# A change to a kernel

A Trainium2 kernel in Tile. Each change is traced through the code before it is run; then its result is given, and at the end why.

## The inputs

From the reference program:

~~~python
D_MODEL = 2048
BATCH = 1
SEQ = 256
DEPTH = 2
HEAD_DIM = 128
N_HEADS_NA = 6
N_HEADS_DIL = 6
N_HEADS_MEM = 4
W_NA = N_HEADS_NA * HEAD_DIM
W_DIL = N_HEADS_DIL * HEAD_DIM
W_MEM = N_HEADS_MEM * HEAD_DIM
MIX_WIDTH = W_NA + W_DIL + W_MEM
IN_SPLITS = (W_NA,) * 4 + (W_DIL,) * 4 + (W_MEM,) * 2
IN_COLS = sum(IN_SPLITS)
N_MEM = 256
GRID_W = 64
NA_WIN_ROWS = 8
NA_WIN_COLS = 16
NA_QCOL_BLOCK = 16
NA_KCOL_BLOCK = 32
DIL_CONFIGS = ((128, 1), (512, 4), (2048, 16))
ROPE_THETA = 10000.0
EPS = 1e-6
NEG = -1e30
SCALE = HEAD_DIM ** -0.5
DEPTH_2 = 1
CHUNK = 64
Q_BLOCK = 128
SSM_WIDTH = 1024
SSM_GROUP = 16
SSM_GROUPS = SSM_WIDTH // SSM_GROUP
SSM_STATE = 64
ATTN_WIDTH = 1024
N_HEADS = 8
HEAD_DIM_2 = ATTN_WIDTH // N_HEADS // 2
V_DIM = 2 * HEAD_DIM_2
IN_WIDTH = SSM_WIDTH + 3 * ATTN_WIDTH + 2 * D_MODEL
_FF_RAW = -(-8 * D_MODEL // 3)
D_FF = -(-_FF_RAW // 256) * 256
N_BUCKETS = 32
MAX_DISTANCE = 128
RMS_EPS = 1e-6
SUBLN_EPS = 1e-5
_drawn_inputs = setup_inputs
def setup_inputs(seed=0):
    out = dict(first_inputs(seed))
    for name, value in second_inputs(seed + 1).items():
        if name != "x":
            out[name + "_2"] = value
    return out
def setup_inputs(seed=0):
    import zlib
    import numpy as np
    out = dict(_drawn_inputs(seed))
    spreads = {}
    factors = {'norm_g': 8.0,
     'na_rpb': 8.0,
     'mem_norm_g': 8.0,
     'norm1_w_2': 3.316,
     'lam_re_2': 64.0,
     'lam_im_2': 40.84,
     'log_step_2': 41.456,
     'ssm_b_re_2': 57.08,
     'ssm_b_im_2': 56.408,
     'ssm_c_re_2': 57.84,
     'ssm_c_im_2': 57.168,
     'b_glu_2': 31.977,
     'q_norm_w_2': 6.792,
     'k_norm_w_2': 6.297,
     'lambda_q1_2': 52.485,
     'lambda_k1_2': 22.852,
     'subln_w_2': 7.052,
     'norm2_w_2': 4.179,
     'lambda_q2_2': 8.0,
     'lambda_k2_2': 8.0}
    for name, (base, spread) in spreads.items():
        noise = np.random.default_rng([zlib.crc32(name.encode()), seed]).standard_normal(out[name].shape)
        drawn = base * np.exp(spread * noise) if base else spread * noise
        out[name] = __import__('jax').numpy.asarray(drawn.astype(out[name].dtype))
    for name, factor in factors.items():
        out[name] = (out[name] * factor).astype(out[name].dtype)
    return out
~~~

## The kernel

This version passes the check below. Parts that the changes do not touch are left out, as marked.

~~~python
import math
from collections import deque
from contextlib import ExitStack
import numpy as np
import concourse.bass as bass
import concourse.tile as tile
from concourse import mybir
from concourse.masks import make_identity
F32 = mybir.dt.float32
F32R = mybir.dt.float32r
AF = mybir.ActivationFunctionType
ALU = mybir.AluOpType
# ... lines 13 to 31 left out
class Bg:
    def __init__(self, width):
        self.width = width
        self.now = 0
        self.wait = deque()
        self.live = []
    def add(self, gen, now=False, delay=2):
        if now:
            self.live.append([self.now + delay, gen, 0])
        else:
            self.wait.append((self.now + delay, gen))
    def idle(self):
        return not self.live and not self.wait
    def step(self):
        self.now += 1
        while self.wait and sum(t[2] for t in self.live) < self.width:
            self.live.append([*self.wait.popleft(), 1])
        for t in list(self.live):
            if t[0] <= self.now:
                try:
                    t[0] = self.now + (next(t[1]) or 1)
                except StopIteration:
                    self.live.remove(t)
    def until(self, cond):
        while not cond():
            assert self.live or self.wait
            self.step()
class Split:
    def __init__(self, pool, n, tag):
# ... lines 61 to 68 stand in the diff
        self.src = [(w, j) for w in plan for j in range(w.shape[0])]
        self.loaded = deque()
        self.nload = 0
        self.nsplit = 0
        self.pieces = {}
    def load(self, upto):
        while self.nload < min(upto, len(self.src)):
            src, j = self.src[self.nload]
            w = self.wpool.tile([128, 2, 512], F32, tag="w", name="w")
            self.nc.sync.dma_start(out=w, in_=src[j])
            self.loaded.append(w)
            self.nload += 1
    def split(self, upto):
        nc = self.nc
        while self.nsplit < min(upto, len(self.src)):
# ... lines 84 to 91 left out
def build(tc, nc, A, out, upto=99):
    ctx = ExitStack()
    with ctx:
        ctx.enter_context(tc.manual_schedule())
        _build(ctx, tc, nc, A, out, upto)
def _build(ctx, tc, nc, A, out, upto):
    pool = lambda name, bufs=1, **k: ctx.enter_context(tc.tile_pool(name=name, bufs=bufs, **k))
    const = pool("const")
# ... lines 100 to 103 left out
    att_ps = pool("attps", 4, space=PSUM)
    stg_p = pool("stg", 4)
    head_p = pool("head", 2)
    sm_p = pool("small", 6)
    bias_p = pool("bias", 2)
    scratch = pool("scratch", 1, space=DRAM)
    bg = Bg(2)
    idn = const.tile([128, 128], F32, name="idn")
    make_identity(nc, idn)
    vec = const.tile([128, A["vecs"].shape[1]], F32, name="vec")
# ... lines 114 to 119 stand in the diff
    VN2 = vec[:, 64:80]
    wqk = const.tile([128, 1], F32, name="wqk")
    nc.vector.tensor_tensor(out=wqk, in0=vec[:, 80:81], in1=vec[:, 81:82], op=ALU.mult)
    nc.vector.tensor_scalar(out=wqk, in0=wqk, scalar1=0.125, scalar2=None, op0=ALU.mult)
    sub8 = const.tile([128, 1], F32, name="sub8")
    nc.vector.tensor_scalar(out=sub8, in0=vec[:, 82:83], scalar1=0.8, scalar2=None, op0=ALU.mult)
    plan = [A["w_mem"][l, c] for l in range(2) for c in range(2)]
    for l in range(2):
# ... lines 128 to 134 stand in the diff
    for a, b in HALVES:
        for c in range(a, b):
            plan += [A["w_gate"][c], A["w_up"][c]]
        plan += [A["w_down"][c, 2 * a:2 * b] for c in range(4)]
    st = Stream(nc, plan, wpool, spool)
    pos = [0]
    def att(shape):
        p = att_ps.tile([128, 512], F32, tag="att", name="att")
        n = int(np.prod(shape))
        names = " ".join("abc"[: len(shape)])
# ... lines 145 to 147 left out
    def linear(src, evac, nk=None):
        n = nk or len(src.hi)
        ps = lin_ps.tile([128, 2, 512], F32, tag="lin", name="lin")
        nkt = 2 * n
        for kt in range(nkt):
            g = kt // 2
            if kt % 2 == 0:
                bg.until(lambda: src.ready[g])
            i = pos[0] // 2
            st.split(i + 1 + AHEAD)
            hi, lo = st.pieces[i]
            j = pos[0] % 2
            for th in range(2):
                xh = src.hi[g][:, kt % 2, th * 128:(th + 1) * 128]
                xl = src.lo[g][:, kt % 2, th * 128:(th + 1) * 128]
                o = ps[:, th, :]
                nc.tensor.matmul(o, xh, hi[:, j, :], start=(kt == 0), stop=False)
                nc.tensor.matmul(o, xh, lo[:, j, :], start=False, stop=False)
                nc.tensor.matmul(o, xl, hi[:, j, :], start=False, stop=(kt == nkt - 1))
            pos[0] += 1
# ... lines 168 to 173 stand in the diff
        ps = att([2, 256])
        for k in range(2):
            for th in range(2):
                nc.tensor.transpose(ps[:, k, th * 128:(th + 1) * 128], src[k][th], idn)
        yield
        g = kts // 2
        hi, lo = dst.hi[g], dst.lo[g]
        if scale is None or isinstance(scale, float) or scale.shape[1] == 1:
            if scale is None:
                nc.scalar.copy(hi, ps)
# ... lines 184 to 197 left out
    def sumsq(src, ss, c):
        for th in range(2):
            junk = head_p.tile([128, 512], F32, tag="junk", name="junk")
            nc.scalar.activation(junk, src[:, th, :], AF.Square, accum_out=ss[:, th, c:c + 1])
    def prep(src, c, dst, scale, ss):
        if ss is not None:
            sumsq(src, ss, c)
            yield
        for h in range(2):
            yield from to_split(blocks(src, 2 * h), dst, 4 * c + 2 * h, scale)
    def rstd_of(ss, rs, n, eps):
        m = sm_p.tile([128, 2], F32, tag="ms", name="ms")
        nc.vector.reduce_sum(out=m, in_=ss, axis=AX.X)
        nc.vector.tensor_scalar(out=m, in0=m, scalar1=1.0 / n, scalar2=eps, op0=ALU.mult, op1=ALU.add)
        nc.gpsimd.tensor_tensor(out=rs, in0=m, in1=mhalf[:, 0:2], op=ALU.pow)
    x = [res.tile([128, 2, 512], F32, name=f"x{c}") for c in range(4)]
    hT = Split(res, 8, "hT")
    ss = res.tile([128, 2, 4], F32, name="ss")
    rs = res.tile([128, 2], F32, name="rs")
    rsh = res.tile([128, 2], F32, name="rsh")
    rsf = res.tile([128, 2], F32, name="rsf")
    ssf = res.tile([128, 2, 4], F32, name="ssf")
    a4 = res.tile([128, 2, 2, 32], F32, name="a4")
# ... lines 221 to 229 stand in the diff
    rsm = p1.tile([128, 2], F32, name="rsm")
    live, olive, glive = [0], [0], [0]
    def stage(n=512):
        bg.until(lambda: live[0] < 4)
        live[0] += 1
        return stg_p.tile([128, 2, n], F32, tag="stg", name="stg")
    def release():
        live[0] -= 1
    mem = [stage() for c in range(4)]
    for c in range(4):
        nc.sync.dma_start(out=mem[c], in_=A["mem"][c])
# ... lines 241 to 249 stand in the diff
        nc.sync.dma_start(out=fg, in_=A["final_g"][:, c * 512:(c + 1) * 512])
        sumsq(x[c], ssf, c)
        yield
        nc.gpsimd.tensor_tensor(out=x[c][:, 0, :], in0=x[c][:, 0, :], in1=fg, op=ALU.mult)
        nc.vector.tensor_tensor(out=x[c][:, 1, :], in0=x[c][:, 1, :], in1=fg, op=ALU.mult)
        yield 2
        yield from prep(x[c], c, hT, VN1, ss)
        if c == 3:
            rstd_of(ssf, rsf, D, EPS)
            m = sm_p.tile([128, 2], F32, tag="ms", name="ms1")
            nc.vector.reduce_sum(out=m, in_=ss, axis=AX.X)
            nc.vector.tensor_tensor(out=m, in0=m, in1=rsf, op=ALU.mult)
            nc.vector.tensor_tensor(out=m, in0=m, in1=rsf, op=ALU.mult)
            nc.vector.tensor_scalar(out=m, in0=m, scalar1=1.0 / D, scalar2=EPS, op0=ALU.mult, op1=ALU.add)
# ... lines 264 to 269 stand in the diff
            nc.sync.dma_start(out=x[c], in_=A["x"][c])
            yield 2
        yield 4
        for c in range(4):
            yield from prep(src[c], c, dst, scale, ss)
        task()
    def scaled(dst, ps, r):
        nc.scalar.activation(dst[:, 0, :], ps[:, 0, :], AF.Copy, scale=r[:, 0:1])
        nc.vector.tensor_scalar(out=dst[:, 1, :], in0=ps[:, 1, :], scalar1=r[:, 1:2], scalar2=None, op0=ALU.mult)
# ... lines 279 to 288 left out
    prep_pool = ExitStack()
    par = ssm_params(nc, tc, prep_pool, A, bg, scratch, head_p, att, idn, a4, stage, release)
    bg.add(par.tasks[0], now=True)
    bg.add(prep_all(x, hT, VNG[0], lambda: rstd_task(ss)), now=True)
    for t in par.tasks[1:]:
        bg.add(t)
    for l in range(2):
        def ev_mk(ps):
            t = stage()
            scaled(t, ps, rsm)
            bg.add(mk_task(l, t))
# ... lines 300 to 314 stand in the diff
            b = bias_p.tile([128, 2, 256], F32, tag="bias", name="bias")
            nc.sync.dma_start(out=b, in_=bias)
        qk = head_p.tile([128, 2, 256], F32, tag="qk", name="qk")
        ps = att([2, 256])
        for th in range(2):
            nc.tensor.transpose(ps[:, 0, th * 128:(th + 1) * 128], qs[:, th, :], idn)
        if kT is None:
            for th in range(2):
                nc.tensor.transpose(ps[:, 1, th * 128:(th + 1) * 128], ks[:, th, :], idn)
        yield
        if kT is None:
# ... lines 326 to 337 left out
        if b is not None:
# ... lines 339 to 342 left out
            for th in range(2):
                nc.scalar.activation(s[:, th, :], s[:, th, :], AF.Exp, bias=mx[:, th:th + 1], scale=-1.0, accum_out=sm[:, th:th + 1])
        else:
            nc.vector.tensor_reduce(out=mx, in_=ps, axis=AX.X, op=ALU.max, negate=True)
            for th in range(2):
                nc.scalar.activation(s[:, th, :], ps[:, th, :], AF.Exp, bias=mx[:, th:th + 1], scale=1.0, accum_out=sm[:, th:th + 1])
# ... lines 349 to 365 left out
        free()
        yield
    def rope(t, n):
        w = n * 128
        for th in range(2):
# ... lines 371 to 373 left out
            c = cos[:, th:th + 1, :].to_broadcast([128, 2 * n, 64])
            nc.gpsimd.tensor_tensor(out=t1[:, 0:w].rearrange("p (u d) -> p u d", d=64), in0=tt, in1=c, op=ALU.mult)
            for h in range(2):
                a = t[:, th, 0:w].rearrange("p (u h d) -> p u h d", h=2, d=64)
                b = t2[:, 0:w].rearrange("p (u h d) -> p u h d", h=2, d=64)
                sn = sin[:, th:th + 1, h * 64:(h + 1) * 64].to_broadcast([128, n, 64])
# ... lines 380 to 383 left out
    for l in range(2):
        S = {}
        O = {}
        def ev_stage(key, nrope=0):
            def ev(ps):
                t = stage()
                S[key] = [t, 0]
                scaled(t, ps, rs)
                if nrope:
                    bg.add(rope(t, nrope))
# ... lines 394 to 401 left out
        def unit(key, u):
            return S[key][0][:, :, u * 128:(u + 1) * 128]
        def cnt(g):
            O[g][1] += 1
        def new_o(g):
            bg.until(lambda: olive[0] < 2)
            olive[0] += 1
            t = o_p.tile([128, 2, 512], F32, tag="o", name="o")
            O[g] = [t, 0]
        def gate_task(g, kg, gt):
            while O[g][1] < 4:
# ... lines 413 to 419 stand in the diff
            glive[0] = 0
        def ev_gate(g, kg):
            def ev(ps):
                bg.until(lambda: not glive[0])
                glive[0] = 1
                gt = g_p.tile([128, 2, 512], F32, tag="gt", name="gt")
                for th in range(2):
# ... lines 427 to 433 stand in the diff
            scaled(t, ps, rs)
            S["MQ"] = [t, 0, 4]
            new_o("M")
            for h in range(4):
# ... lines 438 to 448 stand in the diff
                S[f"B{g}"].append(3)
                for i in range(2):
                    a = unit(f"A{g}", 2 * i), unit(f"A{g}", 2 * i + 1), unit(f"B{g}", 2 + i)
                    bias = A["nab"][l, HEADS1[4 * g + i][1]] if HEADS1[4 * g + i][0] == "na" else A["dlb"]
                    bg.add(attend(*a, O[g][0][:, :, i * 128:(i + 1) * 128], bias, None,
                                  lambda g=g: (use(f"A{g}", f"B{g}")(), cnt(g))))
            def ev_c(ps):
                ev_stage(f"C{g}", 2 * nr[1])(ps)
                S[f"C{g}"].append(2)
                for i in range(2, 4):
                    kq = f"B{g}" if i == 2 else f"C{g}"
                    a = unit(kq, 0), unit(kq, 1), unit(f"C{g}", i)
                    bias = A["nab"][l, HEADS1[4 * g + i][1]] if HEADS1[4 * g + i][0] == "na" else A["dlb"]
                    keys = ("B", "C") if i == 2 else ("C",)
# ... lines 463 to 472 stand in the diff
                if l == 0:
                    bg.add(prep(x[c], c, hT, VNG[1], ss))
                    if c == 3:
                        bg.add(iter_task(lambda: rstd_task(ss)))
                else:
                    bg.add(between(c))
            return ev
        for c in range(4):
            linear(yT, ev_out(c))
        yT.fresh()
    b1.close()
# ... lines 484 to 488 left out
    oy_p = right.enter_context(tc.tile_pool(name="oy", bufs=1, side="right"))
    OA = [oy_p.tile([128, 2, 512], F32, name=f"oa{g}") for g in range(2)]
# ... lines 491 to 494 left out
    ssm_p = left.enter_context(tc.tile_pool(name="ssm", bufs=1))
    par_p = left.enter_context(tc.tile_pool(name="par", bufs=4))
    gelu_p = left.enter_context(tc.tile_pool(name="gelu", bufs=2))
    scan_p = left.enter_context(tc.tile_pool(name="scan", bufs=3))
    V = ssm_p.tile([128, 2, 32, 64], F32, name="V")
    nc.sync.dma_start(out=lamv, in_=A["lams"])
    def lam_task():
# ... lines 502 to 506 left out
        nc.scalar.activation(e, e, AF.Exp)
        nc.vector.tensor_tensor(out=nlam, in0=e[:, 1:2], in1=e[:, 0:1], op=ALU.subtract)
        nc.vector.tensor_scalar(out=nlam, in0=nlam, scalar1=-LAMBDA_INIT, scalar2=None, op0=ALU.add)
    def ev_u(c):
        def ev(ps):
            t = stage()
            scaled(t, ps, rs)
            bg.add(u_task(c, t), now=True)
# ... lines 515 to 522 left out
    def loads(q, kinds):
        tiles = []
        for k in kinds:
            t = par_p.tile([128, 8, 128], F32, tag="par", name="par")
            nc.sync.dma_start(out=t, in_=par.dram[k][q])
            tiles.append(t)
        return tiles
    def drive(c):
        nxt = loads(2 * c, ("br", "bi"))
        yield 4
        for q in (2 * c, 2 * c + 1):
            cur, nxt = nxt, loads(2 * c + 1, ("br", "bi")) if q % 2 == 0 else None
# ... lines 535 to 541 left out
                yield
                nc.scalar.copy(V[:, r, 8 * q:8 * q + 8, 1:64], ps[:, :, 0:63])
        sdone[0] += 1
    def scan():
        nc.gpsimd.memset(V[:, :, :, 0:1], 0.0)
        while sdone[0] < 2:
            yield
        for k in range(1, 63):
            t = scan_p.tile([128, 2, 2, 32], F32, tag="scan", name="scan")
            s = V[:, :, :, k].rearrange("p (o s) b -> p o s b", o=1).to_broadcast([128, 2, 2, 32])
# ... lines 552 to 560 stand in the diff
        yield 4
        u = UY[q].rearrange("p (b k) -> p b k", k=64)
        ps = att([8, 64])
        for b in range(8):
            nc.tensor.matmul(ps[:, b, :], kk[:, b, :], u[:, b, :], start=True, stop=False)
            nc.tensor.matmul(ps[:, b, :], dr[:, b, :], V[:, 0, 8 * q + b, :], start=False, stop=False)
            nc.tensor.matmul(ps[:, b, :], di[:, b, :], V[:, 1, 8 * q + b, :], start=False, stop=True)
            if b % 3 == 2:
                yield
        if q < 3:
            bg.add(emit_y(q + 1, loads(q + 1, ("k", "dr"))), now=True)
        yield
        y = ps.rearrange("p a b -> p (a b)")
        w = gelu_p.tile([128, 512], F32, tag="gw", name="gw")
        nc.scalar.activation(w, y, AF.Square)
        nc.vector.tensor_scalar(out=w, in0=w, scalar1=0.044715, scalar2=1.0, op0=ALU.mult, op1=ALU.add)
        nc.vector.tensor_tensor(out=w, in0=w, in1=y, op=ALU.mult)
        yield 2
        nc.scalar.activation(w, w, AF.Tanh, scale=GELU_C)
        nc.vector.scalar_tensor_tensor(out=w, in0=w, scalar=1.0, in1=y, op0=ALU.add, op1=ALU.mult)
        yield
        g = w.rearrange("p (b k) -> p b k", k=64)
        o = UY[q].rearrange("p (t b i) -> p t b i", t=2, i=32)
        for th in range(2):
# ... lines 585 to 591 stand in the diff
            nc.scalar.activation(j[:, 0:w], t[:, th, 0:w], AF.Square)
            r = sm_p.tile([128, 8], F32, tag="qr", name="qr")
            nc.vector.reduce_sum(out=r[:, 0:2 * n], in_=j[:, 0:w].rearrange("p (u d) -> p u d", d=64), axis=AX.X)
            yield
            nc.gpsimd.tensor_scalar(out=r[:, 0:2 * n], in0=r[:, 0:2 * n], scalar1=1.0 / 64, scalar2=EPS, op0=ALU.mult, op1=ALU.add)
            nc.gpsimd.tensor_tensor(out=r[:, 0:2 * n], in0=r[:, 0:2 * n], in1=mhalf[:, 0:2 * n], op=ALU.pow)
            yield
# ... lines 599 to 605 stand in the diff
        ps = att([2, 256])
        for i, a in enumerate((qs, ks)):
            for th in range(2):
                nc.tensor.transpose(ps[:, i, th * 128:(th + 1) * 128], a[:, th, :], idn)
        yield
        nc.scalar.activation(qk[:, 0, :], ps[:, 0, :], AF.Copy, scale=wqk)
        nc.vector.tensor_copy(qk[:, 1, :], ps[:, 1, :])
        yield
        e = [head_p.tile([128, 2, 256], F32, tag=t, name="e" + t) for t in ("s", "rt")]
        mx = sm_p.tile([128, 2, 2], F32, tag="mx", name="mx")
# ... lines 616 to 626 left out
        for m in range(2):
            for th in range(2):
                nc.scalar.activation(e[m][:, th, :], e[m][:, th, :], AF.Exp, bias=mx[:, m, th:th + 1], scale=-1.0, accum_out=sm[:, m, th:th + 1])
# ... lines 630 to 661 left out
        nc.gpsimd.tensor_scalar(out=q[:, 0, :], in0=q[:, 0, :], scalar1=1e-5, scalar2=None, op0=ALU.add)
        nc.gpsimd.tensor_tensor(out=q[:, 0, :], in0=q[:, 0, :], in1=mhalf[:, 0:2], op=ALU.pow)
        nc.gpsimd.tensor_tensor(out=q[:, 0, :], in0=q[:, 0, :], in1=q[:, 1, :], op=ALU.mult)
        yield 2
        nc.vector.tensor_tensor(out=o, in0=o, in1=q[:, 0, :].rearrange("p (t o) -> p t o", o=1).to_broadcast([128, 2, 128]), op=ALU.mult)
        free()
        yield
    S2 = {}
    def ev_qkv(key, n, uses):
        def ev(ps):
# ... lines 672 to 678 stand in the diff
        places = {0: ("A", 0, "B", 2), 1: ("A", 2, "B", 3), 2: ("B", 0, "C", 2), 3: ("C", 0, "C", 3)}
        def u(key, i):
            return S2[f"{key}{g}"][0][:, :, i * 128:(i + 1) * 128]
        for i in which:
            a, n, b, m = places[i]
            def free(keys={a, b}):
                for k in keys:
                    e = S2[f"{k}{g}"]
                    e[1] -= 1
# ... lines 688 to 694 stand in the diff
            t = stage()
            for th in range(2):
                nc.scalar.activation(t[:, th, :], ps[:, th, :], AF.Tanh, scale=rsh[:, th:th + 1])
            gates[key] = t
        return ev
    lam_task()
    sdone = [0]
    linear(hT, ev_u(0))
    bg.add(drive(0), now=True)
    linear(hT, ev_u(1))
    bg.add(drive(1), now=True)
    bg.add(scan(), now=True)
    for g in range(2):
        linear(hT, ev_qkv(f"A{g}", 4, 2))
        linear(hT, ev_qkv(f"B{g}", 2, 3))
        add_heads(g, (0, 1))
# ... lines 711 to 716 stand in the diff
    t_p = left.enter_context(tc.tile_pool(name="t2", bufs=1))
    ysT = Split(t_p, 4, "ysT")
    yaT = Split(t_p, 4, "yaT")
    y2 = [t.rearrange("p (t w) -> p t w", t=2) for t in UY]
    def ys_task(scale):
        for q in range(4):
            yield from to_split(blocks(y2[q], 0), ysT, 2 * q, scale)
    def ya_task(g):
        while hdone[g] < 4:
            yield
        for h in range(2):
            yield from to_split(blocks(OA[g], 2 * h), yaT, 4 * g + 2 * h, sub8)
    def ev_glu(c):
        def ev(ps):
            bgl = bias_p.tile([128, 512], F32, tag="bias", name="bgl")
            nc.sync.dma_start(out=bgl, in_=A["b_glu"][:, c * 512:(c + 1) * 512])
            for th in range(2):
                z = head_p.tile([128, 512], F32, tag="rt", name="gz")
                nc.vector.tensor_tensor(out=z, in0=ps[:, th, :], in1=bgl, op=ALU.add)
                nc.scalar.activation(z, z, AF.Tanh, scale=0.5)
                for q in range(2):
# ... lines 738 to 751 stand in the diff
        nc.vector.tensor_tensor(out=a[:, 1, :], in0=a[:, 1, :], in1=b[:, 1, :], op=ALU.add)
        yield 2
        live[0] -= 1
        for h in range(2):
            yield from to_split(blocks(a, 2 * h), mT, 4 * j + 2 * h, 0.5)
        live[0] -= 1
    def ev_mix(key, j=None):
        def ev(ps):
            t = gates[key]
# ... lines 761 to 771 stand in the diff
        if j == 0:
            bg.until(bg.idle)
            right.close()
            right = ExitStack()
# ... lines 776 to 782 stand in the diff
        nc.gpsimd.tensor_tensor(out=r2h, in0=rs, in1=rsh, op=ALU.mult)
    def ev_out2(c):
        def ev(ps):
            for th in range(2):
                nc.vector.scalar_tensor_tensor(out=x[c][:, th, :], in0=x[c][:, th, :], scalar=rsf[:, th:th + 1], in1=ps[:, th, :], op0=ALU.mult, op1=ALU.add)
            bg.add(prep(x[c], c, hT, VN2, ss))
            if c == 3:
                bg.add(iter_task(rstd2))
        return ev
    for c in range(4):
        linear(mT, ev_out2(c))
    left.close()
    right.close()
    act_p = ctx.enter_context(tc.tile_pool(name="act", bufs=1))
# ... lines 797 to 805 left out
    def ff_task(t, i):
        for h in range(2):
            yield from to_split(blocks(t, 2 * h), aT, 4 * i + 2 * h, None)
        live[0] -= 1
    def ev_ffu(i):
        def ev(ps):
# ... lines 812 to 814 left out
            bg.add(ff_task(t, i))
# ... lines 816 to 823 left out
    for a, b in HALVES:
        for i in range(b - a):
            linear(hT, ev_ffg)
            linear(hT, ev_ffu(i))
        for c in range(4):
            linear(aT, ev_down(c, b == 11), nk=2 * (b - a))
        aT.fresh()
class ssm_params:
    def __init__(self, nc, tc, stack, A, bg, scratch, head_p, att, idn, a4, stage, release):
        self.dram = {k: [scratch.tile([128, 8, 128], F32, name=f"{k}{q}") for q in range(4)]
                     for k in ("br", "bi", "dr", "di", "k")}
        p = stack.enter_context(tc.tile_pool(name="prep", bufs=1, side="right"))
        raw_p = stack.enter_context(tc.tile_pool(name="praw", bufs=2, side="right"))
        mul = lambda o, a, b: nc.gpsimd.tensor_tensor(out=o, in0=a, in1=b, op=ALU.mult)
        add = lambda o, a, b: nc.vector.tensor_tensor(out=o, in0=a, in1=b, op=ALU.add)
# ... lines 839 to 845 left out
        nc.scalar.dma_start(out=par, in_=A["s_par"])
        nc.scalar.dma_start(out=dsk, in_=A["s_d"])
        def small():
            W = {}
            def w(n):
                if n not in W:
                    W[n] = p.tile([128, 32], F32, name="sw_" + n)
                return W[n]
            ts = lambda o, a, s1, s2, o0, o1: nc.vector.tensor_scalar(out=o, in0=a, scalar1=s1, scalar2=s2, op0=o0, op1=o1)
# ... lines 855 to 860 stand in the diff
            mul(w("m"), w("lr"), w("dt"))
            mul(w("ang"), li, w("dt"))
            yield
            nc.scalar.activation(w("m"), w("m"), AF.Exp)
            ts1(w("n"), w("ang"), 1.0 / (2 * math.pi), ALU.mult)
            ts1(w("n"), w("n"), MAGIC, ALU.add)
            ts1(w("n"), w("n"), MAGIC, ALU.subtract)
            yield
            for c in CODY:
# ... lines 870 to 908 left out
            self.small = True
            yield
        def part(e):
            q, z = e // 2, 4 * (e % 2)
            s = slice(4 * e, 4 * e + 4)
            braw = raw_p.tile([128, 2, 4, 32], F32, tag="braw", name="braw")
            nc.sync.dma_start(out=braw, in_=A["s_b"][e])
            craw = raw_p.tile([128, 2, 4, 32], F32, tag="craw", name="craw")
            nc.sync.dma_start(out=craw, in_=A["s_c"][e])
# ... lines 918 to 923 stand in the diff
            def muls(out, t, n, ar, ai, br, bi):
                v = t[:, 0:4 * n * 32].rearrange("p (b t c) -> p b t c", b=4, c=32)
                mul(out, ar, br)
                nc.vector.tensor_tensor(out=v, in0=ai, in1=bi, op=ALU.mult)
                return v
            def bc(a, n):
                return a.to_broadcast([128, 4, n, 32])
            f_r = bc(fr[:, s].rearrange("p (b t c) -> p b t c", t=1, c=1), 1)
            f_i = bc(fi[:, s].rearrange("p (b t c) -> p b t c", t=1, c=1), 1)
            b_r = braw[:, 0].rearrange("p b (t c) -> p b t c", t=1)
            b_i = braw[:, 1].rearrange("p b (t c) -> p b t c", t=1)
            B = [x[:, :, 3:4, :] for x in X]
            v1 = muls(B[0], t1, 1, f_r, f_i, b_r, b_i)
            v2 = muls(B[1], t2, 1, f_r, f_i, b_i, b_r)
            nc.vector.tensor_scalar(out=craw[:, 1], in0=craw[:, 1], scalar1=-1.0, scalar2=None, op0=ALU.mult)
            yield
            sub(B[0], B[0], v1)
            add(B[1], B[1], v2)
            P = [t[:, s, 2::-1].rearrange("p b (t o) -> p b t o", o=1).to_broadcast([128, 4, 3, 32]) for t in (pr, pi)]
# ... lines 943 to 949 stand in the diff
            ca = [ca_[:, r, :].rearrange("p (b t c) -> p b t c", b=4, c=32) for r in range(2)]
            P = [t[:, s, :].rearrange("p b (t o) -> p b t o", o=1).to_broadcast([128, 4, 4, 32]) for t in (pr, pi)]
# ... lines 952 to 958 stand in the diff
                ps = att([4, 128])
                for b in range(4):
                    nc.tensor.transpose(ps[:, b, :], X[r][:, b].rearrange("p t c -> p (t c)"), idn)
                yield
                bt = head_p.tile([128, 4, 128], F32, tag="junk", name="bt")
                nc.scalar.copy(bt, ps)
                nc.scalar.dma_start(out=self.dram[k][q][:, z:z + 4, :], in_=bt)
            for r, k in ((0, "dr"), (1, "di")):
                nc.scalar.dma_start(out=self.dram[k][q][:, z:z + 4, :], in_=ca[r].rearrange("p b t c -> p b (t c)"))
# ... lines 968 to 992 left out
def token_of():
    j = np.arange(T)
    th, p = j // 128, j % 128
    return th * 128 + (p % 32) * 4 + p // 32
def pack_w(w, cols=None, rows=None):
    if rows is not None:
        w = w[rows]
    if cols is not None:
        w = w[:, cols]
    k, n = w.shape
    return np.ascontiguousarray(w.reshape(k // 256, 2, 128, n // 512, 512).transpose(3, 0, 2, 1, 4))
def cols_in1():
    na = [0, 768, 1536, 2304]
    dl = [3072, 3840, 4608, 5376]
    mq, mg = 6144, 6656
    def c(part, head):
# ... lines 1009 to 1021 stand in the diff
    return np.concatenate(out)
def cols_in2():
    def c(part, h):
        return np.arange(1024 * part + h * HD, 1024 * part + (h + 1) * HD)
    out = [np.arange(0, 1024)]
    for g in range(2):
        h = range(4 * g, 4 * g + 4)
        out += [c(1, h[0]), c(2, h[0]), c(1, h[1]), c(2, h[1])]
        out += [c(1, h[2]), c(2, h[2]), c(3, h[0]), c(3, h[1])]
        out += [c(1, h[3]), c(2, h[3]), c(3, h[2]), c(3, h[3])]
    for j in range(4):
        out += [np.arange(4096 + 512 * j, 4608 + 512 * j), np.arange(6144 + 512 * j, 6656 + 512 * j)]
    return np.concatenate(out)
ROWS_OUT1 = np.concatenate([np.arange(1536, 2048), np.arange(0, 1536)])
# ... lines 1036 to 1038 left out
def pack_x(x, tok):
    x = x.reshape(T, D)
    if tok is not None:
# ... lines 1042 to 1045 left out
def layout(inp):
# ... lines 1047 to 1050 left out
    a["mem"] = pack_x(inp["mem"], None)
# ... lines 1052 to 1055 left out
    i = np.arange(T)
# ... lines 1057 to 1059 left out
    dr = np.clip(r[None, :] - r[:, None] + 7, 0, 14)
    dc = np.clip(c[None, :] - c[:, None] + 15, 0, 30)
    nab = np.where(ok, inp["na_rpb"][:, :, dr, dc], np.float32(NEG))
# ... lines 1063 to 1067 left out
    inv = (np.float32(10000.0) ** (-np.arange(64, dtype=np.float32) / np.float32(64))).astype(np.float32)
    ang = (tok.astype(np.float32)[:, None] * inv[None, :]).astype(np.float32)
    cs_, sn_ = np.cos(ang), np.sin(ang)
    a["cos"] = np.ascontiguousarray(cs_.reshape(2, 128, 64).transpose(1, 0, 2)).astype(np.float32)
    a["sin"] = np.ascontiguousarray(np.concatenate([-sn_, sn_], 1).reshape(2, 128, 128).transpose(1, 0, 2)).astype(np.float32)
# ... lines 1073 to 1080 left out
    a["w_glu"] = pack_w(inp["w_glu_2"][0])
# ... lines 1082 to 1106 left out
def kernel(**inputs):
    import concourse.bacc as bacc
    from concourse.bass_utils import run_bass_kernel_spmd
# ... lines 1110 to 1119 left out
~~~

## The check

Each version is built for the chip and then run in the instruction-level simulator with its race detector on. The run must end, and the outputs must be finite and agree with the reference within bounds. A version can fail by a data race, a semaphore race, a deadlock, NaN or inf, wrong values, a read of memory that it has not written, or a refusal by the build. The simulator fills memory that was never written with NaN and refuses most reads of bytes that still belong to an earlier tile. Tile gives a tile its slot at its first write; tiles of one tag take their slots in the order in which the code first writes them, while other ready work may be reordered; a deadlock over slots is found when the kernel is built.

## Change 1, to the kernel above

~~~diff
--- before.py
+++ after.py
@@ -61,8 +61,9 @@
         self.hi = [pool.tile([128, 2, T], F32R, tag=f"{tag}h{i}", name=f"{tag}h{i}") for i in range(n)]
         self.lo = [pool.tile([128, 2, T], F32R, tag=f"{tag}l{i}", name=f"{tag}l{i}") for i in range(n)]
         self.fresh()
-    def fresh(self):
+    def fresh(self, scaled=False):
         self.ready = [False] * len(self.hi)
+        self.scaled = not scaled
 class Stream:
     def __init__(self, nc, plan, wpool, spool):
         self.nc, self.wpool, self.spool = nc, wpool, spool
@@ -114,6 +115,8 @@
     nc.scalar.dma_start(out=vec, in_=A["vecs"])
     mhalf = const.tile([128, 16], F32, name="mhalf")
     nc.vector.memset(mhalf, -0.5)
+    warm = const.tile([128, 1], F32, name="warm")
+    nc.scalar.activation(warm, mhalf[:, 0:1], AF.Exp)
     VNG = [vec[:, 0:16], vec[:, 16:32]]
     VMG = vec[:, 32:48]
     VN1 = vec[:, 48:64]
@@ -128,7 +131,7 @@
         plan += [A["w_in1"][l, c] for c in range(14)]
         plan += [A["w_out1"][l, c] for c in range(4)]
     w2, wp, wa = A["w_in2"], A["w_ps"], A["w_pa"]
-    plan += [w2[c] for c in range(10)] + [A["w_glu"][c] for c in range(2)] + [w2[10], wp[0], wa[0], w2[11], wp[1], wa[1]]
+    plan += [w2[c] for c in range(11)] + [A["w_glu"][c] for c in range(2)] + [w2[11], wp[0], wa[0], wp[1], wa[1]]
     for j in range(2, 4):
         plan += [w2[8 + 2 * j], w2[9 + 2 * j], wp[j], wa[j]]
     plan += [A["w_out2"][c] for c in range(4)]
@@ -168,6 +171,7 @@
             if j == 1:
                 del st.pieces[i]
             if kt == nkt - 1:
+                bg.until(lambda: src.scaled)
                 evac(ps)
             bg.step()
     def to_split(src, dst, kts, scale):
@@ -221,9 +225,12 @@
     def rstd_task(ss, eps=EPS):
         rstd_of(ss, rs, D, eps)
         nc.gpsimd.tensor_scalar(out=rsh, in0=rs, scalar1=0.5, scalar2=None, op0=ALU.mult)
+        hT.scaled = True
     b1 = ExitStack()
     p1 = b1.enter_context(tc.tile_pool(name="b1", bufs=1))
     yT = Split(p1, 8, "yT")
+    yT.fresh(True)
+    hT.fresh(True)
     mkT = [p1.tile([128, 4, 256], F32, name=f"mkT{l}") for l in range(2)]
     mv = [p1.tile([128, 2, 512], F32, name=f"mv{l}") for l in range(2)]
     ssm_ = p1.tile([128, 2, 4], F32, name="ssm_")
@@ -241,9 +248,11 @@
         st.load((2, 4, 5, 5)[c])
     def mem_task():
         for c in range(4):
-            yield from prep(mem[c], c, yT, VMG, ssm_)
+            yield from prep(mem[c], c, yT, VMG, None)
+            sumsq(mem[c], ssm_, c)
             release()
         rstd_of(ssm_, rsm, D, EPS)
+        yT.scaled = True
     bg.add(mem_task())
     def between(c):
         fg = bias_p.tile([128, 512], F32, tag="bias", name="fg")
@@ -264,6 +273,7 @@
             nc.gpsimd.tensor_tensor(out=rs, in0=m, in1=mhalf[:, 0:2], op=ALU.pow)
             nc.gpsimd.tensor_tensor(out=rs, in0=rs, in1=rsf, op=ALU.mult)
             nc.gpsimd.tensor_scalar(out=rsh, in0=rs, scalar1=0.5, scalar2=None, op0=ALU.mult)
+            hT.scaled = True
     def prep_all(src, dst, scale, task):
         yield 10
         for c in range(4):
@@ -300,15 +310,18 @@
         linear(yT, ev_mk)
         linear(yT, lambda ps: scaled(mv[l], ps, rsm))
     yT.fresh()
-    bg.until(bg.idle)
-    prep_pool.close()
-    o_p = b1.enter_context(tc.tile_pool(name="o", bufs=2))
-    g_p = b1.enter_context(tc.tile_pool(name="gt", bufs=1))
-    p1 = b1.enter_context(tc.tile_pool(name="b1b", bufs=1))
-    cos = p1.tile([128, 2, 64], F32, name="cos")
-    sin = p1.tile([128, 2, 128], F32, name="sin")
-    nc.sync.dma_start(out=cos, in_=A["cos"])
-    nc.sync.dma_start(out=sin, in_=A["sin"])
+    o_p = g_p = cos = sin = None
+    def open_b1():
+        bg.until(bg.idle)
+        prep_pool.close()
+        nonlocal o_p, g_p, cos, sin
+        o_p = b1.enter_context(tc.tile_pool(name="o", bufs=2))
+        g_p = b1.enter_context(tc.tile_pool(name="gt", bufs=1))
+        p1 = b1.enter_context(tc.tile_pool(name="b1b", bufs=1))
+        cos = p1.tile([128, 2, 64], F32, name="cos")
+        sin = p1.tile([128, 2, 128], F32, name="sin")
+        nc.sync.dma_start(out=cos, in_=A["cos"])
+        nc.sync.dma_start(out=sin, in_=A["sin"])
     def attend(qs, ks, v, o, bias, kT, free):
         b = None
         if bias is not None:
@@ -413,7 +426,7 @@
                 yield
             for th in range(2):
                 nc.vector.scalar_tensor_tensor(out=gt[:, th, :], in0=gt[:, th, :], scalar=rsh[:, th:th + 1], in1=O[g][0][:, th, :], op0=ALU.mult, op1=ALU.mult)
-                yield
+            yield 2
             olive[0] -= 1
             for h in range(2):
                 yield from to_split(blocks(gt, 2 * h), yT, 4 * kg + 2 * h, None)
@@ -427,7 +440,7 @@
                     nc.scalar.activation(gt[:, th, :], ps[:, th, :], AF.Tanh, scale=rsh[:, th:th + 1])
                 for th in range(2):
                     nc.vector.scalar_tensor_tensor(out=gt[:, th, :], in0=gt[:, th, :], scalar=1.0, in1=ps[:, th, :], op0=ALU.add, op1=ALU.mult)
-                bg.add(gate_task(g, kg, gt))
+                bg.add(gate_task(g, kg, gt), delay=4)
             return ev
         def ev_mq(ps):
             t = stage()
@@ -438,11 +451,12 @@
                 bg.add(attend(t[:, :, h * 128:(h + 1) * 128], None, mv[l][:, :, h * 128:(h + 1) * 128],
                               O["M"][0][:, :, h * 128:(h + 1) * 128], None, mkT[l][:, h, :],
                               lambda: (use("MQ")(), cnt("M"))))
-        linear(hT, ev_mq)
         for g in range(3):
             nr = [HEADS1[4 * g][0] == "dl", HEADS1[4 * g + 2][0] == "dl"]
             linear(hT, ev_stage(f"A{g}", 4 * nr[0]))
             def ev_b(ps):
+                if o_p is None:
+                    open_b1()
                 ev_stage(f"B{g}", 2 * nr[1])(ps)
                 new_o(g)
                 S[f"A{g}"].append(2)
@@ -463,10 +477,12 @@
                     bg.add(attend(*a, O[g][0][:, :, i * 128:(i + 1) * 128], bias, None,
                                   lambda g=g, keys=keys: (use(*[k + str(g) for k in keys])(), cnt(g))))
             linear(hT, ev_b)
+            if g == 0:
+                linear(hT, ev_mq)
             linear(hT, ev_c)
             linear(hT, ev_gate(*((("M", 0), (0, 1), (1, 2))[g])))
         linear(hT, ev_gate(2, 3))
-        hT.fresh()
+        hT.fresh(True)
         def ev_out(c):
             def ev(ps):
                 nc.vector.tensor_add(x[c], x[c], ps)
@@ -552,9 +568,9 @@
             nc.gpsimd.tensor_tensor(out=t, in0=s, in1=a4, op=ALU.mult)
             nc.gpsimd.tensor_tensor(out=V[:, :, :, k + 1], in0=V[:, :, :, k + 1], in1=t[:, :, 0, :], op=ALU.add)
             nc.gpsimd.tensor_tensor(out=V[:, :, :, k + 1], in0=V[:, :, :, k + 1], in1=t[:, :, 1, :], op=ALU.add)
-            if k == 60:
-                bg.add(emit_y(0, loads(0, ("k", "dr"))), now=True)
-            yield
+            if k == 58:
+                bg.add(emit_y(0, loads(0, ("k", "dr"))), now=True, delay=6)
+            yield 1 + (k % 3 == 0)
     def emit_y(q, now):
         kk, dr = now
         di, = loads(q, ("di",))
@@ -585,7 +601,8 @@
             nc.vector.transpose(out=o[:, th], in_=g[:, :, th * 32:(th + 1) * 32])
         sdone[0] += 1
         yield
-    def qknorm(t, n):
+    normed = set()
+    def qknorm(t, n, key):
         w = n * 128
         for th in range(2):
             j = head_p.tile([128, 512], F32, tag="junk", name="qj")
@@ -599,7 +616,11 @@
             tt = t[:, th, 0:w].rearrange("p (u d) -> p u d", d=64)
             nc.vector.tensor_tensor(out=tt, in0=tt, in1=r[:, 0:2 * n].rearrange("p (u o) -> p u o", o=1).to_broadcast([128, 2 * n, 64]), op=ALU.mult)
             yield
-    def diff_head(qs, ks, v, o, h, free):
+        normed.add(key)
+    def diff_head(key, qs, ks, v, o, h, free):
+        while key not in normed:
+            yield
+        yield 2
         b = bias_p.tile([128, 2, 256], F32, tag="bias", name="rb")
         nc.sync.dma_start(out=b, in_=A["relb"][h])
         qk = head_p.tile([128, 2, 256], F32, tag="qk", name="qk")
@@ -672,7 +693,7 @@
             t = stage()
             S2[key] = [t, uses]
             scaled(t, ps, rs)
-            bg.add(qknorm(t, n))
+            bg.add(qknorm(t, n, key))
         return ev
     hdone = [0, 0]
     def add_heads(g, which):
@@ -688,7 +709,7 @@
                     if e[1] == 0:
                         live[0] -= 1
                 hdone[g] += 1
-            bg.add(diff_head(u(a, n), u(a, n + 1), u(b, m), OA[g][:, :, i * 128:(i + 1) * 128], 4 * g + i, free))
+            bg.add(diff_head(f"{a}{g}", u(a, n), u(a, n + 1), u(b, m), OA[g][:, :, i * 128:(i + 1) * 128], 4 * g + i, free))
     gates = {}
     def ev_sig(key):
         def ev(ps):
@@ -711,6 +732,7 @@
         linear(hT, ev_qkv(f"C{g}", 2, 2))
         add_heads(g, (2, 3))
     linear(hT, ev_sig("s0"))
+    linear(hT, ev_sig("a0"))
     bg.until(lambda: sdone[0] == 6)
     left.close()
     left = ExitStack()
@@ -738,14 +760,14 @@
                     y = y2[2 * c + q][:, th, :]
                     nc.vector.scalar_tensor_tensor(out=y, in0=z[:, q * 256:(q + 1) * 256], scalar=1.0, in1=y, op0=ALU.add, op1=ALU.mult)
         return ev
-    bg.add(ys_task(0.5))
+    bg.add(ys_task(0.5), now=True)
     bg.add(ya_task(0))
-    linear(hT, ev_sig("a0"))
     bg.add(ya_task(1))
+    linear(hT, ev_sig("s1"))
     linear(ysT, ev_glu(0))
     linear(ysT, ev_glu(1))
     ysT.fresh()
-    bg.add(ys_task(0.25))
+    bg.add(ys_task(0.25), now=True)
     mT = None
     def m_task(j, a, b):
         nc.gpsimd.tensor_tensor(out=a[:, 0, :], in0=a[:, 0, :], in1=b[:, 0, :], op=ALU.add)
@@ -761,11 +783,10 @@
             for th in range(2):
                 nc.vector.scalar_tensor_tensor(out=t[:, th, :], in0=t[:, th, :], scalar=1.0, in1=ps[:, th, :], op0=ALU.add, op1=ALU.mult)
         return ev
-    linear(hT, ev_sig("s1"))
+    linear(hT, ev_sig("a1"))
     for j in range(4):
         if j > 1:
             linear(hT, ev_sig(f"s{j}"))
-        if j:
             linear(hT, ev_sig(f"a{j}"))
         linear(ysT, ev_mix(f"s{j}"))
         linear(yaT, ev_mix(f"a{j}"))
@@ -776,7 +797,7 @@
             m_p = right.enter_context(tc.tile_pool(name="mT", bufs=1, side="right"))
             mT = Split(m_p, 8, "mT")
         bg.add(m_task(j, gates[f"s{j}"], gates[f"a{j}"]))
-    hT.fresh()
+    hT.fresh(True)
     r2h = res.tile([128, 2], F32, name="r2h")
     def rstd2():
         rstd_task(ss)
@@ -855,6 +876,7 @@
             ts1 = lambda o, a, s1, o0: nc.vector.tensor_scalar(out=o, in0=a, scalar1=s1, scalar2=None, op0=o0)
             stt = lambda o, a, s, b, o0, o1: nc.vector.scalar_tensor_tensor(out=o, in0=a, scalar=s, in1=b, op0=o0, op1=o1)
             li = par[:, 1, :]
+            yield 10
             nc.scalar.activation(w("dt"), par[:, 2, :], AF.Exp)
             ts1(w("lr"), par[:, 0, :], -1e-4, ALU.min)
             yield
@@ -918,6 +940,8 @@
             yield 3
             while not self.small:
                 yield
+            if e == 1:
+                yield 7
             t1 = head_p.tile([128, 512], F32, tag="rt", name="t1")
             t2 = head_p.tile([128, 512], F32, tag="s", name="t2")
             X = [head_p.tile([128, 4, 4, 32], F32, tag=t, name="X" + t) for t in ("qk", "pT")]
@@ -943,7 +967,7 @@
             bb = [bc(x, 3) for x in B]
             v1 = muls(X[0][:, :, 0:3, :], t1, 3, P[0], P[1], bb[0], bb[1])
             v2 = muls(X[1][:, :, 0:3, :], t2, 3, P[0], P[1], bb[1], bb[0])
-            yield 2
+            yield 3
             sub(X[0][:, :, 0:3, :], X[0][:, :, 0:3, :], v1)
             add(X[1][:, :, 0:3, :], X[1][:, :, 0:3, :], v2)
             ca_ = stage()
@@ -952,7 +976,7 @@
             c_ = [bc(craw[:, r].rearrange("p b (t c) -> p b t c", t=1), 4) for r in range(2)]
             v1 = muls(ca[0], t1, 4, P[0], P[1], c_[0], c_[1])
             v2 = muls(ca[1], t2, 4, P[0], P[1], c_[1], c_[0])
-            yield 2
+            yield 4
             add(ca[0], ca[0], v1)
             sub(ca[1], ca[1], v2)
             for r, k in ((0, "br"), (1, "bi")):
@@ -1009,13 +1033,15 @@
         kind, h = head
         s = (na if kind == "na" else dl)[part] + h * HD
         return np.arange(s, s + HD)
-    out = [np.arange(mq, mq + 512)]
+    out = []
     def gates(g):
         return [c(3, HEADS1[4 * g + i]) for i in range(4)]
     for g in range(3):
         h = HEADS1[4 * g:4 * g + 4]
         out += [c(0, h[0]), c(1, h[0]), c(0, h[1]), c(1, h[1])]
         out += [c(0, h[2]), c(1, h[2]), c(2, h[0]), c(2, h[1])]
+        if g == 0:
+            out.append(np.arange(mq, mq + 512))
         out += [c(0, h[3]), c(1, h[3]), c(2, h[2]), c(2, h[3])]
         out += gates(g - 1) if g else [np.arange(mg, mg + 512)]
     out += gates(2)
~~~

### Trace

**Step 1. The hunks in order.**
- `Split.fresh(scaled=False)` gains a flag; `fresh()` gives `scaled = True`, `fresh(True)` gives False.
- `warm` [128,1] is written by an Exp that reads `mhalf`.
- `plan` has chunks of `w_in2`, `w_glu`, `w_ps` and `w_pa` reordered.
- `linear` waits for `src.scaled` before `evac`.
- `rstd_task`, `mem_task` and `between` set the flag; `yT` and `hT` start False.
- `mem_task` takes the sum of squares after the transposes.
- `open_b1` defers closing `prep_pool` and opening `o`, `gt`, `cos`, `sin`.
- Gate yields and delay change; `ev_mq` moves behind B0.
- `hT.fresh(True)` comes before the output projections.
- `scan` starts `emit_y(0)` at k=58 with delay 6, with a different yield.
- `normed` orders `diff_head` behind `qknorm`.
- a0, s1, a1 move earlier; `ys_task` becomes `now`.
- `small` and `part` get more yields; `cols_in1` moves the mq block.

**Step 2. Do the weights arrive in the order consumed?** In `cols_in2`, u is chunks 0 and 1, the heads are 2 to 7, and s0, a0, s1, a1 are 8, 9, 10, 11.
Consumption is 0..7, s0=8, a0=9, s1=10, glu 0 and 1, a1=11, then wp0, wa0, wp1, wa1.
The plan reads `range(11)`, two glu, `w2[11], wp[0], wa[0], wp[1], wa[1]`. They agree.
With `if j:` gone, the a line sits under `if j > 1`, so j=2 takes 12, 13, wp2, wa2 and j=3 takes 14, 15, wp3, wa3, as the plan has them.

For `w_in1`: A0, B0, mq, C0, mg, then A1, B1, C1, gates0, A2, B2, C2, gates1, gates2, which is 14 chunks. The loop runs A, B, `ev_mq` at g=0, C, gate, and ends with `ev_gate(2, 3)`. Equal.

**Step 3. Can a `scaled` wait never be met, or be met too early?** `yT`: False at first. `mem_task` ends with `rstd_of(ssm_, ...)` and `yT.scaled = True`, so `rsm` is emitted before `scaled(t, ps, rsm)`. `yT.fresh()` then returns True for the gate phase, and its consumer `ev_out` uses no factor.

`hT`: False at first; `prep_all` ends in `task()`, which is `rstd_task`. After layer 0, `fresh(True)`, then `iter_task(lambda: rstd_task(ss))` at c=3. After layer 1, `between(3)` sets the flag after `rsh`. After the mix, `rstd2` calls `rstd_task` and emits `r2h` in the same call, so no evac falls between. `ysT`, `yaT`, `mT` and `aT` take True from `__init__`. Each setter is already queued when its wait comes.

**Step 4. Is `mem[c]` still intact for the late `sumsq`?** `to_split` transposes from `src` and writes `dst`; the call precedes `release()`. All four columns of `ssm_` are written before `rstd_of`. `warm` reads `mhalf` after its memset and nobody reads `warm`.

**Step 5. Are `cos` or `o_p` used while None?** `nonlocal` follows only lines that do not use those names, so it is legal. `new_o` comes after `open_b1` in `ev_b`.
The earlier evac is A0, which adds `rope` if `HEADS1[0]` is "dl". `HEADS1` is left out. `ROWS_OUT1` lists the memory rows, then 0..1535 in natural order; with six na heads of 128 columns, group 0 would be all na. So no rope precedes `open_b1`. It runs from an evac, outside any task, so `bg.until(bg.idle)` is not re-entrant.

**Step 6. Can `stage()` inside `part` meet four live tiles?** There, `bg.until` would step the generator that is executing, which Python refuses.
Earlier the maximum was mk0, mk1 and two `ca_`: a call saw at most 3. Now A0 may also be live, giving 3 before any `ca_`. Two overlapping `ca_` would make a call see 4.

Offsets in a part: `yield 3`, then `yield`, then `yield 3`, so `stage()` is at 7; `yield 4` and one yield per r end near 13; the next part starts after that.
With `if e == 1: yield 7`, part 1 trails part 0 by 7, so its `ca_` spans about 14..20 against 7..13. They alternate, and a call sees 3.
The release lines and the yields near lines 968 to 992 are left out, so this is a close fit and not a proof.

**Step 7. `o` tiles, bufs 2.** First writes now go O0, OM, since the attends are queued in that order. O1 needs OM's slot while O0 is still held: `olive` falls in gate task M, queued before `new_o(1)`, whose `until` waits for it.
Slots come from free ones: stage tiles mk0 and mk1 wait behind the parts while `ca_` tiles cycle, so out-of-order release already occurs. At g=2, `new_o` gets O0's slot after `gate_task(0, 1)`.
Stages: A0, B0, MQ fill three, C0 makes four; A1 waits for A0, whose two attends are queued.

**Step 8. Does `emit_y(0)` read V before the scan ends?** Let k=58 run at tick s. 58%3=1, so k=59 is at s+1, k=60 at s+2 with `yield 2`, k=61 at s+4, k=62 at s+5, which writes V[63]. `emit_y` starts at s+6 and yields 4 before its matmuls. Closed.
At k=1 and a middle k=30, only the pace differs.

**Step 9. `normed`.** Keys: `ev_qkv` registers "A0", "B0", "C0"; `places` gives A, A, B, C for q and k, passed as `f"{a}{g}"`. Every `qknorm` is queued before its heads in FIFO order, so a waiting head holds one of two places while `qknorm` is running or finished. No cycle.

**Step 10. Does early `ys_task` let `ev_glu` take a third "rt"?** `head_p` has 2 per tag; two live heads hold two, and a third write would wait on later reads.
Stages: A1, B1, C1, s0 are four; a0 waits for A1 (heads 0 and 1). s1 waits for B1, used by heads 0, 1 and 2. So when glu starts, only head 3 can be live, leaving one "rt" free. a1 then waits for C1, which head 3 frees. The live set is s0, a0, s1, a1, exactly four; s2 waits for `m_task(0)`, which is queued.

**Step 11. `ysT` twice.** The second `ys_task` is added after both glu evacs, so it reads the gated `y2`; its writes follow the glu matmuls, which Tile orders. Its `att` tile is one beside those of at most two heads or `ya_task`s, the place `emit_y` held before; the heads' own tiles are partly left out.

**Step 12. Weighing.** No order, index or factor disagrees. The riskiest new accesses are the part's `ca_ = stage()` with A0 live, closed by `if e == 1: yield 7`, and the "rt" tile in `ev_glu`, closed by `bg.until(lambda: live[0] < 4)` in s1. If something fails, a build stop or slot deadlock at those two comes first. The forecast is that it passes.

Verdict before the run: it passes the check (chance of passing: 79 in 100).

### Result

The version passed the check.

## Why change 1 passed

A near version read memory that it had not written, or went out of bounds:

~~~text
RuntimeError: Attempt to read data for sbuf tensor rsm_155 (id: 59) accessed memory that's uninitialized
~~~

From that version to this one:

~~~diff
--- before.py
+++ after.py
@@ -62,6 +62,7 @@
         self.lo = [pool.tile([128, 2, T], F32R, tag=f"{tag}l{i}", name=f"{tag}l{i}") for i in range(n)]
         self.fresh()
-    def fresh(self):
+    def fresh(self, scaled=False):
         self.ready = [False] * len(self.hi)
+        self.scaled = not scaled
 class Stream:
     def __init__(self, nc, plan, wpool, spool):
@@ -171,4 +172,5 @@
                 del st.pieces[i]
             if kt == nkt - 1:
+                bg.until(lambda: src.scaled)
                 evac(ps)
             bg.step()
@@ -224,7 +226,10 @@
         rstd_of(ss, rs, D, eps)
         nc.gpsimd.tensor_scalar(out=rsh, in0=rs, scalar1=0.5, scalar2=None, op0=ALU.mult)
+        hT.scaled = True
     b1 = ExitStack()
     p1 = b1.enter_context(tc.tile_pool(name="b1", bufs=1))
     yT = Split(p1, 8, "yT")
+    yT.fresh(True)
+    hT.fresh(True)
     mkT = [p1.tile([128, 4, 256], F32, name=f"mkT{l}") for l in range(2)]
     mv = [p1.tile([128, 2, 512], F32, name=f"mv{l}") for l in range(2)]
@@ -245,9 +250,8 @@
         for c in range(4):
             yield from prep(mem[c], c, yT, VMG, None)
-        for c in range(4):
             sumsq(mem[c], ssm_, c)
             release()
-            yield
         rstd_of(ssm_, rsm, D, EPS)
+        yT.scaled = True
     bg.add(mem_task())
     def between(c):
@@ -270,4 +274,5 @@
             nc.gpsimd.tensor_tensor(out=rs, in0=rs, in1=rsf, op=ALU.mult)
             nc.gpsimd.tensor_scalar(out=rsh, in0=rs, scalar1=0.5, scalar2=None, op0=ALU.mult)
+            hT.scaled = True
     def prep_all(src, dst, scale, task):
         yield 10
@@ -478,5 +483,5 @@
             linear(hT, ev_gate(*((("M", 0), (0, 1), (1, 2))[g])))
         linear(hT, ev_gate(2, 3))
-        hT.fresh()
+        hT.fresh(True)
         def ev_out(c):
             def ev(ps):
@@ -793,5 +798,5 @@
             mT = Split(m_p, 8, "mT")
         bg.add(m_task(j, gates[f"s{j}"], gates[f"a{j}"]))
-    hT.fresh()
+    hT.fresh(True)
     r2h = res.tile([128, 2], F32, name="r2h")
     def rstd2():
~~~

The place most easily broken is the first use of `rsm`. `ev_mk` runs `scaled(t, ps, rsm)`, while `rsm` is written only by `rstd_of(ssm_, rsm, D, EPS)` at the end of `mem_task`. The change transposes the raw `mem` tiles first (`prep(mem[c], c, yT, VMG, None)`), so the wait of `linear(yT, ev_mk)` on `src.ready[g]` concerns the split tiles and says nothing about the row factor.

In the near version, `mem_task` had a second loop after all the transposes, with a `yield` after each `sumsq`. All groups could be ready while `rstd_of` was still some background steps away. The evacuation was then written before the code that produces `rsm`, and the message names that tensor: `rsm_155 ... accessed memory that's uninitialized`. The reader is likely that `scaled`; the message does not name the instruction.

This version adds `bg.until(lambda: src.scaled)` before `evac(ps)`, starts with `yT.fresh(True)`, and sets `yT.scaled = True` only after `rstd_of`. It also folds `sumsq` into the first loop. The deciding rule comes from the code: Python emission order must place the write of a factor before its reader, since a dependency needs an earlier write to point to.

On a chip. No chip run of this version is shown, and a pass in the simulator leaves that open.

The trace in hindsight. The forecast was right. Step 3 decided it: it follows each `fresh(True)` to its setter and puts the write of `rsm` before `scaled(t, ps, rsm)`. The chunk order of step 2, the scan ticks of step 8 (k=62 at s+5, `emit_y` at s+6) and the stage counts of step 10 agree with the printed lines.

Step 5 infers the head kinds, as `HEADS1` is left out. Step 6 rests on unseen release lines, and steps 7 and 11 partly on unseen bodies. The pass settles those doubts for the simulator and this build order. The riskiest access named in step 12 was another place than the near fault.

To carry over. When a scale factor is moved off the path that marks an operand ready, check that the evacuation waits for a flag set after the factor's write has been emitted, not only for the operand's ready flags.
